# A change to a kernel

A Trainium2 kernel in Tile. Each change is traced through the code before it is run; then its result is given, and at the end why.

## The inputs

From the reference program:

~~~python
D_MODEL = 1024
BATCH = 1
SEQ = 256
DEPTH = 2
GRID_W = 64
CTX_LEN = 256
N_MOD = 9
RMS_EPS = 1e-6
GN_EPS = 1e-6
D_FF = 2816
NA_HEADS = 8
NA_HEAD_DIM = 64
NA_WIDTH = NA_HEADS * NA_HEAD_DIM
WIN_R = 8
WIN_C = 16
HY_WIDTH = D_MODEL - NA_WIDTH
HY_BANDS = 8
HY_EMB = 1 + 2 * HY_BANDS
HY_ORDER = 64
HY_TARGET = 1e-2
HY_FAST_PCT = 0.3
HY_SLOW_PCT = 1.5
EVEN_IN = 3 * NA_WIDTH + 3 * HY_WIDTH
EVEN_CAT = NA_WIDTH + HY_WIDTH
RET_HEADS = 4
RET_KEY_DIM = D_MODEL // RET_HEADS
RET_VAL_DIM = 2 * RET_KEY_DIM
RET_QK = RET_HEADS * RET_KEY_DIM
RET_V = RET_HEADS * RET_VAL_DIM
RET_IN = 2 * RET_QK + 2 * RET_V
RET_CHUNK = 128
ROPE_BASE = 10000.0
DEPTH_2 = 1
HEAD_DIM = 64
MIX_WIDTH = D_MODEL
N_HEADS = MIX_WIDTH // HEAD_DIM
N_HEADS_B = N_HEADS // 4
N_HEADS_A = N_HEADS - N_HEADS_B
WIDTH_A = N_HEADS_A * HEAD_DIM
WIDTH_B = N_HEADS_B * HEAD_DIM
DILATED_PATTERNS = ((128, 1), (512, 4), (2048, 16))
DIL_BLOCK = 128
MOBA_BLOCK = 256
MOBA_TOPK = 3
MOBA_QCHUNK = 64
def setup_inputs(seed=0):
    out = dict(first_inputs(seed))
    for name, value in second_inputs(seed + 1).items():
        if name != "x":
            out[name + "_2"] = value
    return out
def setup_inputs(seed=0):
    import zlib
    import numpy as np
    out = dict(_drawn_inputs(seed))
    spreads = {}
    factors = {'na_q_gain': 8.0,
     'na_k_gain': 8.0,
     'na_rpb': 8.0,
     'hy_conv_b': 8.0,
     'hy_fb1': 6.974,
     'hy_fb2': 6.078,
     'hy_fb3': 5.008,
     'hy_freq': 8.0,
     'g_out_b_2': 3.424,
     'g_cross_2': 8.0,
     'g_mem_2': 8.0,
     'g_ffn2_2': 3.884}
    for name, (base, spread) in spreads.items():
        noise = np.random.default_rng([zlib.crc32(name.encode()), seed]).standard_normal(out[name].shape)
        drawn = base * np.exp(spread * noise) if base else spread * noise
        out[name] = jnp.asarray(drawn.astype(out[name].dtype))
    for name, factor in factors.items():
        out[name] = (out[name] * factor).astype(out[name].dtype)
    return out
~~~

## The kernel

This version passes the check below. Parts that the changes do not touch are left out, as marked.

~~~python
from contextlib import ExitStack, nullcontext
from functools import partial
import numpy as np
import concourse.bass as bass
import concourse.tile as tile
from concourse import bacc as _bacc
from concourse import mybir
from concourse._compat import with_exitstack
FT = mybir.dt.float32
FR = mybir.dt.float32r
AF = mybir.ActivationFunctionType
OP = mybir.AluOpType
AX = mybir.AxisListType.X
S = 256
D = 1024
KT = 8
FF = 2816
NFF = 22
EPS = 1e-6
NEG = -1e30
GROUPS = ((0, 8), (8, 16), (16, 22))
def tables():
# ... lines 23 to 45 left out
    t["t_const"] = np.concatenate([
        np.eye(128),
        np.full((128, 1), 1 / 1024), np.full((128, 1), 1 / 768), np.full((128, 1), 1 / 256),
        np.tile(np.eye(32, 2), (4, 1))], 1)
    return {k: np.ascontiguousarray(v, dtype=np.float32) for k, v in t.items()}
def by_rows(a):
    return np.concatenate([a[..., :128, :128], a[..., 128:, :]], -1)
# ... lines 53 to 67 left out
def weights(a):
    def cut(w, n):
        k, m = w.shape
        return w.reshape(k // 128, 128, m // n, n).transpose(2, 1, 0, 3).reshape(m // n, 128, k // 128 * n)
    def cols(w, *spans):
        return np.concatenate([w[:, i:j] for i, j in spans], 1)
    out = {}
# ... lines 75 to 91 left out
WEIGHTS = ("ffn_a_in", "ffn_a_out", "ffn_b_in", "ffn_b_out", "even_in", "even_out", "ret_in", "ret_out", "w_ffn1_gu_2",
           "w_ffn1_down_2", "w_in_2", "w_out_2", "w_cq_2", "w_ckv_2", "w_co_2", "w_ffn2_gu_2", "w_ffn2_down_2")
LOW = -100
T5 = 8
VEC = (("c", 16), ("bmod0", 72), ("bmod1", 72), ("norm", 48), ("ffn1", 8), ("mix", 8), ("out_a", 6), ("out_b", 2),
       ("cross", 8), ("mem", 8), ("ffn2", 8), ("final", 8), ("convw", 36), ("convb", 12), ("hyd", 4), ("qk", 2),
       ("hyb", 4))
VECS = sum(n for _, n in VEC)
def layouts(a):
    cols = lambda *ks: np.concatenate([a[k].reshape(-1, 128).T for k in ks], 1)
# ... lines 102 to 107 left out
    v["qk"] = np.tile(np.concatenate([a["na_q_gain"], a["na_k_gain"]]).T, (2, 1))
# ... lines 109 to 115 left out
class Kernel:
    def __init__(self, ctx, tc, d):
        self.tc, self.nc, self.d = tc, tc.nc, d
        nc = self.nc
        self.cp = ctx.enter_context(tc.tile_pool(name="cp", bufs=1))
        self.stp = ctx.enter_context(tc.tile_pool(name="stp", bufs=6))
        self.wp = ctx.enter_context(tc.tile_pool(name="wp", bufs=11))
        self.hp = ctx.enter_context(tc.tile_pool(name="hp", bufs=16))
        self.gp = ctx.enter_context(tc.tile_pool(name="gp", bufs=20))
        self.fp = ctx.enter_context(tc.tile_pool(name="fp", bufs=8))
        self.tp = ctx.enter_context(tc.tile_pool(name="tp", bufs=2))
        self.mp = ctx.enter_context(tc.tile_pool(name="mp", bufs=1))
        self.ap = ctx.enter_context(tc.tile_pool(name="accp", bufs=2))
        self.sp = ctx.enter_context(tc.tile_pool(name="sp", bufs=4))
        self.pp = ctx.enter_context(tc.tile_pool(name="pp", bufs=2, space=bass.MemoryType.PSUM))
        self.dp = ctx.enter_context(tc.tile_pool(name="dp", bufs=1, space=bass.MemoryType.DRAM))
        cst = self.cp.tile([128, 133], FT, name="cst")
        nc.sync.dma_start(cst, d["t_const"])
        vec = self.cp.tile([128, VECS], FT, name="vec")
# ... lines 135 to 143 left out
        self.mhalf = self.cp.tile([128, 16], FT, name="mhalf")
        nc.gpsimd.memset(self.mhalf, -0.5)
        self.x = [self.cp.tile([128, 512], FT, name=f"x{k}") for k in range(KT)]
# ... lines 147 to 151 left out
        self.rate = 0
    def settle(self):
        if self.later:
            self.later.pop(0)()
    def fill(self, n=1):
        for _ in range(min(n, len(self.queue))):
            self.queue.pop(0)()
    def ps(self, tag):
        return self.pp.tile([128, 512], FT, name="p" + tag, tag="p" + tag)
    def t(self, tag, dt=FT, bufs=2):
        return self.tp.tile([128, 512], dt, name="t" + tag, tag="t" + tag, bufs=bufs)
    def g(self, dt=FT):
        return self.gp.tile([128, 512], dt, name="g", tag="g")
    def f(self, dt=FT):
        return self.fp.tile([128, 512], dt, name="f", tag="f")
    def h(self, dt=FT):
        return self.hp.tile([128, 512], dt, name="h", tag="h")
    def small(self, n, tag="n"):
        bufs = 6 if tag == "l" else 4
        return self.sp.tile([128, 16], FT, name="s" + tag, tag="s" + tag, bufs=bufs)[:, :n]
    def split(self, src, hi, lo):
        self.nc.scalar.activation(hi, src, AF.Copy)
        self.nc.vector.tensor_sub(lo, src, hi.bitcast(FT))
    def pair(self, alloc, n):
        if n == 512:
            return alloc(FR), alloc(FR)
        a = alloc(FR)
        return a[:, :256], a[:, 256:]
    def stage(self):
        return self.stp.tile([128, 1024], FT, name="st", tag="st")
    def w(self, dt=FR):
        return self.wp.tile([128, 1024], dt, name="w", tag="w")
    def wide(self, *srcs):
        n = sum(src.shape[-1] for src in srcs)
        st, o = self.stage()[:, :n], 0
        for src in srcs:
            self.nc.sync.dma_start(st[:, o:o + src.shape[-1]], src)
            o += src.shape[-1]
        pair = self.w()[:, :n], self.w()[:, :n]
        self.split(st, *pair)
        return pair
    def wblock(self, src, n=128):
        return [t.rearrange("p (k n) -> p k n", n=n) for t in self.wide(src)]
    def wblocks(self, w, b0):
        return [self.wblock(w[b]) for b in (b0, b0 + 1)]
    def wblocks_at(self, w, cg):
        return self.wblocks(w, 2 * cg)
    def mm3(self, out, lh, ll, rh, rl, start, stop):
        mm = self.nc.tensor.matmul
        mm(out, ll, rh, start=start, stop=False, skip_group_check=True)
        mm(out, lh, rl, start=False, stop=False, skip_group_check=True)
        return mm(out, lh, rh, start=False, stop=stop, skip_group_check=True)
    def mm4(self, out, lhsT, rhs, start=True, stop=True):
        return self.nc.tensor.matmul(out, lhsT, rhs, start=start, stop=stop, skip_group_check=True)
    def vectors(self):
# ... lines 207 to 209 left out
        self.gain = {k: v[k] for k in ("ffn1", "mix", "out_a", "out_b", "cross", "mem", "ffn2", "final")}
        self.convw = v["convw"].rearrange("p (a n) -> p a n", a=3)
        self.convb, self.hyd, self.hyb = v["convb"], v["hyd"], v["hyb"]
        self.cs = self.cp.tile([128, 8, 32], FT, name="cs")
        nc.gpsimd.memset(self.cs, 0.0)
        nc.scalar.activation(self.cs[:, :, 0:2], v["c"].rearrange("p (s k) -> p k s", s=2), AF.Silu)
        self.modv = [self.cp.tile([128, 72, 2], FT, name=f"modv{l}") for l in range(2)]
        self.modA = [self.cp.tile([128, 3, 8, 2], FT, name=f"modA{l}") for l in range(2)]
        self.gate = [self.cp.tile([128, 3, 8, 2], FT, name=f"gate{l}") for l in range(2)]
        self.half = self.cp.tile([128, 1], FT, name="half")
        nc.gpsimd.memset(self.half, 0.5)
        self.one = self.cp.tile([128, 1], FT, name="one")
        nc.gpsimd.memset(self.one, 1.0)
        self.qkg = self.cp.tile([128, 2], FT, name="qkg")
        nc.vector.tensor_scalar(self.qkg[:, 0:1], v["qk"][:, 0:1], 0.125, None, op0=OP.mult)
        nc.vector.tensor_scalar(self.qkg[:, 1:2], v["qk"][:, 1:2], 1.0, None, op0=OP.mult)
    def spread_c(self):
        nc = self.nc
        self.cb = [self.cp.tile([128, 1024], FT, name=f"cb{s}") for s in range(2)]
        for t, k in zip(self.cb, ("c", "c_ctx")):
            src = self.d[k]
            nc.sync.dma_start(t, bass.AP(tensor=src.tensor, offset=src.offset, ap=[[0, 128], [1, 1024]]))
            nc.scalar.activation(t, t, AF.Silu)
    def mod_steps(self, l, chs):
        return [partial(self.mod_part, l, ch, b) for ch in chs for b in range(8)]
    def mod_part(self, l, ch, b):
        nc = self.nc
        S = 1 if l == 1 and ch >= 5 else 2
        v = self.modv[l][:, 8 * ch:8 * ch + 8, :S]
        n = 8 * ch + b
        st = self.stage()
        nc.sync.dma_start(st, self.d["l_mod"][72 * l + n - 16])
        with self.tc.high_priority(LOW):
            for s in range(S):
                nc.vector.tensor_tensor_reduce(
                    out=self.mp.tile([128, 1024], mybir.dt.bfloat16, name="junk", tag="junk"), in0=st, in1=self.cb[s], scale=1.0,
# ... lines 246 to 255 left out
    def sq_add(self, key, src, first):
        nc = self.nc
        n = src.shape[-1]
        if first:
            self.acc[key] = self.ap.tile([128, 256], FT, name="acc", tag="acc")
            nc.scalar.activation(self.acc[key][:, :n], src, AF.Square)
        else:
            q = self.t("3")[:, :n]
            nc.scalar.activation(q, src, AF.Square)
            nc.vector.tensor_add(self.acc[key][:, :n], self.acc[key][:, :n], q)
    def rstd_sums(self, key, width):
        nc = self.nc
        acc = self.acc.pop(key)
        pb = self.ps("d")
        for u in range(2):
            self.mm4(pb[:, 256 + u:257 + u], acc[:, 128 * u:128 * u + 128], self.inv[width])
        ms = self.small(2)
        nc.vector.tensor_scalar(ms, pb[:, 256:258], EPS, None, op0=OP.add)
        rs = self.small(2)
        nc.gpsimd.tensor_tensor(rs, ms, self.mhalf[:, :2], op=OP.pow)
        return rs, pb
    def rstd_spread(self, rs, pb):
        for u in range(2):
            self.nc.tensor.transpose(pb[:, 128 * u:128 * u + 128], rs[:, u:u + 1].to_broadcast([128, 128]), self.ident)
        return pb[:, :256]
    def rstd_rows(self, key, width):
        rs, pb = self.rstd_sums(key, width)
        return rs, self.rstd_spread(rs, pb)
    def load_rows(self, key, src):
        nc = self.nc
        st = [self.stage() for _ in range(2)]
# ... lines 287 to 297 left out
        return st
    def norm_apply(self, src, A, B, pb, hi, lo):
        nc = self.nc
        t = self.t("4")[:, :256]
        nc.vector.scalar_tensor_tensor(t, src, A, pb, op0=OP.mult, op1=OP.mult)
        if B is None:
            self.split(t, hi, lo)
        else:
            nc.scalar.activation(hi, t, AF.Identity, bias=B)
            nc.vector.scalar_tensor_tensor(lo, t, B, hi.bitcast(FT), op0=OP.add, op1=OP.subtract)
    def alloc_h(self, n):
        return [self.pair(self.h, n) for _ in range(KT)]
    def first_norm(self, wi):
        nc = self.nc
        w = self.d["l_mod0"]
        hs = self.alloc_h(512)
        ws = []
        def load(q):
            sv = []
            for k in range(KT):
                v = self.f() if q == 2 else self.g()
                nc.sync.dma_start(v, w[q, :, k])
                sv.append(v)
            return sv
        def product(q):
            pm[q] = self.ps("c")
            for k in range(KT):
                g = 32 * (k % 4)
                last = self.mm4(pm[q][g:g + 32, :], self.cs[:, k, :], svs[q][k], k < 4, k >= 4)
            return last
# ... lines 328 to 347 left out
        def part(k):
            for j in range(2):
                for p, i in zip(pss[j], range(2)):
                    wh, wl = ws[2 * (k // 4) + i]
                    o = 512 * j + 128 * (k % 4)
                    last = self.mm3(p, wh[:, o:o + 128], wl[:, o:o + 128], hs[k][0], hs[k][1], k == 0, k == KT - 1)
            return last
        def weights(k0):
            ks = slice(128 * k0, 128 * k0 + 512)
            ws.extend(self.wide(wi[b][:, ks], wi[b + 1][:, ks]) for b in (0, NFF))
# ... lines 358 to 362 left out
        pss = [(self.ps("a"), self.ps("b")) for _ in range(2)]
        pbs = [self.rstd_spread(self.rs.pop(("x", s)), self.ps("d")) for s in range(2)]
        pm = {}
        last = None
        def do(f, *a):
            nonlocal last
            with self.tc.issue_after(last.ins) if last else nullcontext():
                last = f(*a)
        for q in range(4):
# ... lines 372 to 380 left out
    def norm_mod(self, l, j, ns, alloc=None):
        hs = []
        alloc = alloc or (lambda: self.alloc_h(256 * ns))
        def part(s):
            if s >= ns:
                return []
            if not hs:
                hs.extend(alloc())
            sl = slice(256 * s, 256 * s + 256)
            hold = []
            def sums():
                hold.extend(self.rstd_sums(("x", s), 1024))
            def apply():
                pb = self.rstd_spread(*hold)
                for k in range(KT):
                    self.norm_apply(self.x[k][:, sl], self.modA[l][:, j, k, s:s + 1],
                                    self.modv[l][:, 24 * j + k, s:s + 1], pb, hs[k][0][:, sl], hs[k][1][:, sl])
            return [sums, apply]
        return hs, part
    def scaled(self, src, gain, hi, lo):
        nc = self.nc
        nc.scalar.activation(hi, src, AF.Copy, scale=gain)
        nc.vector.scalar_tensor_tensor(lo, src, gain, hi.bitcast(FT), op0=OP.mult, op1=OP.subtract)
    def late_rstd(self, key, width):
        rs, pb = self.rstd_rows(key, width)
        rb = self.g()[:, :256]
        self.nc.vector.tensor_copy(rb, pb)
        return rs, rb
    def norm_late(self, gain):
        hs = self.alloc_h(256)
        for k in range(KT):
            self.scaled(self.x[k][:, :256], gain[:, k:k + 1], *hs[k])
        out = []
        def sums():
            out.extend(self.rstd_sums(("x", 0), 1024))
        def spread():
            rb = self.g()[:, :256]
            self.nc.vector.tensor_copy(rb, self.rstd_spread(*out))
            out[1] = rb
        self.later = [sums, spread]
        return hs, out
    def load_x(self, s):
        nc = self.nc
        src = self.d["x"][0] if s == 0 else self.d["ctx"][0]
        st = self.load_rows(("x", s), src)
        sl = slice(256 * s, 256 * s + 256)
        for k in range(KT):
            pt = self.ps("ab"[k % 2])
            for u in range(2):
                nc.tensor.transpose(pt[:, 128 * u:128 * u + 128], st[u][:, 128 * k:128 * k + 128], self.ident)
            if k % 2:
                nc.scalar.activation(self.x[k][:, sl], pt[:, :256], AF.Copy)
            else:
                nc.vector.tensor_copy(self.x[k][:, sl], pt[:, :256])
    def residual(self, cg, s, pss, gate, final):
        nc = self.nc
        for i, p in enumerate(pss):
            c = 2 * cg + i
            xs = self.x[c][:, 256 * s:256 * s + 256]
            nc.vector.scalar_tensor_tensor(xs, p, gate(c, s), xs, op0=OP.mult, op1=OP.add)
            if final:
                self.sq_add(("x", s), xs, c == 0)
    def project_out(self, load, kts, rhs, ns, gate, final=True, after=None, tag="c"):
        def product(ws, cg, s0, n, pss, between=None):
            for c, (wh, wl) in enumerate(ws):
                for k in range(kts):
                    rh, rl = rhs(k)
                    self.mm3(pss[c][:, :n], wh[:, k, :], wl[:, k, :], rh[:, s0:s0 + n], rl[:, s0:s0 + n],
                             k == 0, k == kts - 1)
                if c == 0 and between:
                    between()
        split = ns == 2 and final
        for cg in range(1 if split else 4):
            ws = load(cg)
            self.fill(self.rate)
            pss = [self.ps(tag) for _ in range(2)]
            product(ws, cg, 0, 256 * ns, pss)
            for s in range(ns):
                self.residual(cg, s, [p[:, 256 * s:256 * s + 256] for p in pss], gate, final)
        if split:
            wss = []
            for cg in (1, 2, 3):
                wss.append(load(cg))
                if cg < 3:
                    self.fill(self.rate)
# ... lines 466 to 474 left out
        elif final and after:
            for f in after(0):
                f()
    def ffn(self, hs, wi, wo, ns, gate, rb=None, after=None, first=None):
        nc = self.nc
        n = 256 * ns
        down = None
        for gi, (f0, f1) in enumerate(GROUPS):
            crate = self.rates[gi][0] if self.rates else 0
            prod = []
            for c in range(f0, f1, 2):
                done = first if c == 0 else None
                if not done:
                    ws = [[self.wblock(wi[b + j]) for b in (c, NFF + c)] for j in range(2)]
                self.fill(crate)
                pss = done or [(self.ps("a"), self.ps("b")) for _ in range(2)]
                groups = [[0], [1]] if (ns == 2 and c == 0 and not done) else [list(range(ns))]
                prods = [self.pair(self.g, n) for _ in range(2)]
                if ns == 1 and c == 0:
                    for ks in (range(6), range(6, KT)):
                        for j in range(2):
                            for p, (wh, wl) in zip(pss[j], ws[j]):
                                for k in ks:
                                    self.mm3(p[:, :256], wh[:, k, :], wl[:, k, :], hs[k][0], hs[k][1],
                                             k == 0, k == KT - 1)
                                if (j, p is pss[j][0]) in ((0, False), (1, True)):
                                    self.settle()
                for segs in groups:
                    sl = slice(256 * segs[0], 256 * segs[-1] + 256)
                    for j in range(2):
                        for p, (wh, wl) in zip(pss[j], ws[j]) if not done and (ns == 2 or c) else ():
                            for k in range(KT):
                                self.mm3(p[:, sl], wh[:, k, :], wl[:, k, :], hs[k][0][:, sl], hs[k][1][:, sl],
                                         k == 0, k == KT - 1)
                            if j == 0 and segs == [0] and ns == 2:
                                self.settle()
                        s = self.t("1")
                        m = self.t("2")
                        if rb is None:
                            nc.scalar.activation(s[:, sl], pss[j][0][:, sl], AF.Silu)
                            nc.vector.tensor_mul(m[:, sl], s[:, sl], pss[j][1][:, sl])
                        else:
                            nc.vector.tensor_mul(s[:, sl], pss[j][0][:, sl], rb[1])
                            nc.scalar.activation(s[:, sl], s[:, sl], AF.Silu)
                            nc.vector.tensor_mul(m[:, sl], pss[j][1][:, sl], rb[1])
                            nc.vector.tensor_mul(m[:, sl], m[:, sl], s[:, sl])
                        self.split(m[:, sl], prods[j][0][:, sl], prods[j][1][:, sl])
                prod += prods
                if down:
                    self.rate = down[0]
                    down[1]()
                    down = None
            down = self.rates[gi][1] if self.rates else 0, partial(
                self.project_out, lambda cg, f0=f0, f1=f1: [self.wblock(wo[2 * cg + c][:, 128 * f0:128 * f1])
                                                            for c in range(2)],
                f1 - f0, lambda k, prod=prod: prod[k], ns, gate, final=f1 == NFF, after=after)
        self.rate = down[0]
        down[1]()
    def mod_gate(self, l, j):
        return lambda c, s: self.gate[l][:, j, c, s:s + 1]
    def hyena_filter(self):
# ... lines 536 to 561 left out
        add, sub = [], []
# ... lines 563 to 579 left out
        self.spec = self.dp.tile([4, 128, 512], FT, name="spec")
# ... lines 581 to 588 left out
    def spectrum(self, p, cs, r, src, even):
        for i in range(2):
            o = 256 * r + 128 * i
            self.mm4(p, cs[:, o:o + 128], src[i], i == 0, i == 1)
            if i == 0:
                self.nc.scalar.activation(even, p, AF.Copy)
    def upper(self, r, even, p):
        if r == 0:
            self.nc.vector.scalar_tensor_tensor(even, even, 2.0, p, op0=OP.mult, op1=OP.subtract)
        else:
            self.nc.vector.scalar_tensor_tensor(even, even, -2.0, p, op0=OP.mult, op1=OP.add)
    def proj_tok(self, hs, w, units, evac, tags="a"):
        ws = [self.wblock(w[:, 1024 * i:1024 * i + 1024], 512) for i in range(4)]
        for u in units:
            p = self.ps(tags[u % len(tags)])
            us = slice(128 * u, 128 * u + 128)
            if u == 1:
                self.settle()
            for k in range(KT):
                if u == 0 and k == 4:
                    self.settle()
                wh, wl = ws[k // 2]
                self.mm3(p, hs[k][0][:, us], hs[k][1][:, us], wh[:, k % 2], wl[:, k % 2], k == 0, k == KT - 1)
            evac(u, p)
    def proj_feat(self, hs, w, b0, sl, evac):
        for j, (wh, wl) in enumerate(self.wblocks(w, b0)):
            p = self.ps("a")
            for k in range(KT):
                self.mm3(p[:, sl], wh[:, k, :], wl[:, k, :], hs[k][0][:, sl], hs[k][1][:, sl], k == 0, k == KT - 1)
            evac(j, p[:, sl])
    def proj_pair(self, hs, w, items):
        ws = [self.wblocks(w, b0) for b0, _ in items]
        ps = [[self.ps(t)[:, :256] for _ in range(2)] for t in "ab"]
        for ks in (range(6), range(6, KT)):
            for i in range(2):
                for j, (wh, wl) in enumerate(ws[i]):
                    for k in ks:
                        self.mm3(ps[i][j], wh[:, k, :], wl[:, k, :], *hs[k], k == 0, k == KT - 1)
                    if k < 6 and i + j == 1:
                        self.settle()
        for i, (_, evac) in enumerate(items):
            for j in range(2):
                evac(j, ps[i][j])
    def even_mixer(self, hs):
        nc, d = self.nc, self.d
        w, wt = d["wf_even_in"], d["wt_even_in"]
        qT = [self.g() for _ in range(4)]
        kT = [self.g() for _ in range(4)]
        vt = [self.g() for _ in range(4)]
        pend = []
        def qk_evac(dst, gi):
            def f(u, p):
                if len(pend) == 3:
                    pend.pop(0)()
                q = self.t("1")
                nc.scalar.activation(q, p, AF.Square)
                ss = self.small(8, "q")
                nc.vector.tensor_reduce(ss, q.rearrange("p (h e) -> p h e", h=8), axis=AX, op=OP.add)
                nc.vector.tensor_scalar(ss, ss, 1.0 / 64, EPS, op0=OP.mult, op1=OP.add)
                rs = self.small(8, "q")
                nc.gpsimd.tensor_tensor(rs, ss, self.mhalf[:, :8], op=OP.pow)
                n = self.t("5", bufs=T5)
                nc.vector.tensor_tensor(n.rearrange("p (h e) -> p h e", h=8), p.rearrange("p (h e) -> p h e", h=8),
                                        rs[:, :, None].to_broadcast([128, 8, 64]), op=OP.mult)
                pend.append(lambda: turn(dst, gi, u, n))
            return f
        def turn(dst, gi, u, n):
            pt = self.ps("d")
            for j in range(4):
                nc.tensor.transpose(pt[:, 128 * j:128 * j + 128], n[:, 128 * j:128 * j + 128], self.ident)
            for j in range(4):
                nc.vector.tensor_scalar(dst[j][:, 128 * u:128 * u + 128], pt[:, 128 * j:128 * j + 128],
                                        self.qkg[:, gi:gi + 1], None, op0=OP.mult)
        def v_evac(u, p):
            nc.scalar.activation(vt[u], p, AF.Copy)
        self.proj_tok(hs, wt[2], range(4), v_evac)
        self.proj_tok(hs, wt[0], range(4), qk_evac(qT, 0), tags="ab")
        self.proj_tok(hs, wt[1], range(4), qk_evac(kT, 1), tags="ab")
        x0, z = {}, {}
        def conv(ch, p):
            i, j = divmod(ch, 4)
            c = self.t("2") if i == 2 else self.f()
            nc.scalar.activation(c, p, AF.Identity, scale=self.convw[:, 1, ch:ch + 1], bias=self.convb[:, ch:ch + 1])
            for s in range(2):
                a = 256 * s
                nc.vector.scalar_tensor_tensor(c[:, a + 1:a + 256], p[:, a:a + 255], self.convw[:, 0, ch:ch + 1],
                                               c[:, a + 1:a + 256], op0=OP.mult, op1=OP.add)
                nc.vector.scalar_tensor_tensor(c[:, a:a + 255], p[:, a + 1:a + 256], self.convw[:, 2, ch:ch + 1],
                                               c[:, a:a + 255], op0=OP.mult, op1=OP.add)
            return c
        full = slice(0, 512)
        keep = {}
        def x1_evac(j, p):
            keep[j] = conv(4 + j, p)
        def v2_evac(j, p):
            v = conv(8 + j, p)
            z[j] = keep[j]
            nc.vector.tensor_mul(z[j], v, z[j])
        def x0_evac(j, p):
            x0[j] = conv(j, p)
        def project(b0, evac, jp):
            self.proj_feat(hs, w, b0 + 2 * jp, full, lambda j, p: evac(2 * jp + j, p))
        project(4, x1_evac, 0)
        while pend:
            pend.pop(0)()
        cat = {}
        heads = [(hh, slice(64 * hh, 64 * hh + 64)) for hh in range(2)]
        def lat_pair(j):
# ... lines 697 to 731 left out
            return po
        def ctx_pair(j, po):
            PTs = []
            ps = [self.ps("b").rearrange("p (a n) -> p a n", a=2) for _ in range(2)]
# ... lines 736 to 776 left out
        def forward(s):
# ... lines 778 to 789 left out
            Y = []
# ... lines 791 to 829 left out
    def decay_consts(self):
# ... lines 831 to 837 left out
        ab = self.small(8, "l")
        nc.vector.tensor_tensor(ab, lg, neg, op=OP.min)
# ... lines 840 to 842 left out
        nc.gpsimd.tensor_tensor(e, base, ab, op=OP.pow)
# ... lines 844 to 857 left out
        mn = self.small(8, "l")
        nc.vector.tensor_scalar(mn, lg, 0.0, None, op0=OP.min)
        self.lg = self.cp.tile([128, 24], FT, name="lg")
# ... lines 861 to 863 left out
    def retention(self, hs, after):
        nc, d = self.nc, self.d
        w, wt, wo = d["wf_ret_in"], d["wt_ret_in"], d["wf_ret_out"]
        both, lat = slice(0, 512), slice(0, 256)
# ... lines 868 to 873 left out
        nc.sync.dma_start(ij, d["t_ij"].rearrange("(a p) n -> p a n", p=128))
        def rotate(dst, p, j, scale):
            sw = self.t("1")[:, :256]
            nc.scalar.activation(sw[0:64], p[64:128], AF.Copy)
            nc.scalar.activation(sw[64:128], p[0:64], AF.Copy)
            nc.vector.scalar_tensor_tensor(dst, p, scale, rope[0][:, j, :], op0=OP.mult, op1=OP.mult)
            nc.vector.scalar_tensor_tensor(sw, sw, scale, rope[1][:, j, :], op0=OP.mult, op1=OP.mult)
            nc.vector.tensor_add(dst, dst, sw)
        def project_q(h):
            q = self.f().rearrange("p (a n) -> p a n", a=2)
            def q_evac(j, p):
                rotate(q[:, j, :], p, j, 1.0)
            self.proj_feat(hs, w, 2 * h, lat, q_evac)
            return q
        def project_k(h):
            k = [self.f() for _ in range(2)]
            def k_evac(j, p):
                rotate(k[j][:, :256], p[:, :256], j, 0.0625)
                nc.scalar.activation(k[j][:, 256:], p[:, 256:], AF.Copy, scale=0.0625)
            self.proj_feat(hs, w, 8 + 2 * h, both, k_evac)
            return k
        def project_v(h):
            v = [(self.g(FR), self.g(FR)) for _ in range(4)]
            def v_evac(u, p):
                self.split(p, *v[u])
            self.proj_tok(hs, wt[h], range(4), v_evac)
            return v
        def project_g(h):
            gs = [self.f() for _ in range(2)]
            def g_evac(u, p):
                nc.scalar.activation(gs[u], p, AF.Silu)
            self.proj_tok(hs, wt[4 + h], range(2), g_evac)
            return gs
# ... lines 907 to 937 left out
        def values(sd, v, gs):
            ys = []
            for qt in range(2):
# ... lines 941 to 949 left out
                ve = self.small(1, "q")
                nc.vector.tensor_scalar(ve, mv[:, 1:2], EPS, None, op0=OP.add)
                rs = self.small(1, "q")
                nc.gpsimd.tensor_tensor(rs, ve, self.mhalf[:, :1], op=OP.pow)
                y = self.t("5", bufs=T5)
                nc.vector.tensor_scalar(y, po, mv[:, 0:1], rs, op0=OP.subtract, op1=OP.mult)
                nc.vector.tensor_mul(y, y, gs[qt])
                ys.append(y)
            return ys
        def turn(ys):
            ch = [self.g(FR).rearrange("p (a n) -> p a n", a=2) for _ in range(2)]
            cl = [self.g(FR).rearrange("p (a n) -> p a n", a=2) for _ in range(2)]
            for qt in range(2):
                qs = slice(128 * qt, 128 * qt + 128)
                pt = self.ps("d").rearrange("p (b n) -> p b n", b=4)
                for b in range(4):
                    nc.tensor.transpose(pt[:, b, :], ys[qt][:, 128 * b:128 * b + 128], self.ident)
                for b in range(2):
                    self.split(pt[:, 2 * b:2 * b + 2, :], ch[b][:, :, qs], cl[b][:, :, qs])
            return ch, cl
        def out(h, ys):
            ch, cl = turn(ys)
            def load(cg):
                pair = [t.rearrange("p (c k n) -> p c k n", c=2, k=4) for t in self.wide(wo[h, cg])]
                return [[t[:, c] for t in pair] for c in range(2)]
            self.project_out(load, 4, lambda k: (ch[k // 2][:, k % 2, :], cl[k // 2][:, k % 2, :]),
                             1, self.mod_gate(1, 1), final=h == 3, after=after)
        q, gs = project_q(0), project_g(0)
        k, v = project_k(0), project_v(0)
        for h in range(4):
# ... lines 980 to 986 left out
                v, gs = project_v(h + 1), project_g(h + 1)
            if h == 2:
                late = ys
                continue
            if h == 3:
                out(2, late)
                self.norm_mem()
                self.mem_piece(0)
            out(h, ys)
    def mix(self, hs, norm):
        nc, d = self.nc, self.d
        w, wt = d["wf_w_in_2"], d["wt_w_in_2"]
        lat = slice(0, 256)
        qT = [self.g().rearrange("p (a n) -> p a n", a=2) for _ in range(4)]
        kT = [self.g().rearrange("p (a n) -> p a n", a=2) for _ in range(4)]
        vt = [[self.g() for _ in range(2)] for _ in range(2)]
        for i in range(4):
            def q_evac(j, p):
                nc.vector.scalar_tensor_tensor(qT[i][:, j, :], p, 0.125, norm[1], op0=OP.mult, op1=OP.mult)
            def k_evac(j, p):
                nc.vector.tensor_mul(kT[i][:, j, :], p, norm[1])
            items = (2 * i, q_evac), (8 + 2 * i, k_evac)
            if i == 0:
                self.proj_pair(hs, w, items)
            else:
                for b0, f in items:
                    self.proj_feat(hs, w, b0, lat, f)
        def v_evac(b):
            def f(u, p):
                nc.scalar.activation(vt[u][b], p, AF.Copy, scale=norm[0][:, u:u + 1])
            return f
        for b in range(2):
            self.proj_tok(hs, wt[b], range(2), v_evac(b))
        lca = self.g()
        nc.sync.dma_start(lca[:, :384], d["t_lca"])
        cat = []
        for i in range(8):
            po = self.ps("c")[:, :256]
            PTs = []
            bts, ps = [], [self.ps("b") for _ in range(2)]
            for hh in range(2):
                h = 2 * i + hh
                bt = self.h()
                nc.sync.dma_start(bt[:, :384], d["l_rel"][h])
                if h < 12:
                    nc.gpsimd.tensor_tensor(bt[:, :384], bt[:, :384], lca[:, :384], op=OP.add)
                bts.append(bt)
            for qs, ks, o in ((slice(0, 128), slice(0, 128), slice(0, 128)),
                              (slice(128, 256), slice(0, 256), slice(128, 384))):
                for hh in range(2):
                    hp = slice(64 * hh, 64 * hh + 64)
                    self.mm4(ps[hh][:, o], qT[i // 2][hp, i % 2, qs], kT[i // 2][hp, i % 2, ks])
            for p, bt in zip(ps, bts):
                s = self.t("4")
                mx = self.small(4, "a")
                sm = self.small(4, "a")
                for qt, (a, b) in enumerate(((0, 128), (128, 384))):
                    nc.vector.tensor_tensor_reduce(out=s[:, a:b], in0=p[:, a:b], in1=bt[:, a:b], scale=1.0,
                                                   scalar=-3e38, op0=OP.add, op1=OP.max, accum_out=mx[:, qt:qt + 1])
                nc.vector.tensor_scalar(mx[:, 2:4], mx[:, 0:2], -1.0, None, op0=OP.mult)
                for qt, (a, b) in enumerate(((0, 128), (128, 384))):
                    nc.scalar.activation(s[:, a:b], s[:, a:b], AF.Exp, bias=mx[:, 2 + qt:3 + qt],
                                         accum_out=sm[:, qt:qt + 1])
                nc.vector.reciprocal(sm[:, 2:4], sm[:, 0:2])
                for qt, (a, b) in enumerate(((0, 128), (128, 384))):
                    nc.vector.tensor_scalar(s[:, a:b], s[:, a:b], sm[:, 2 + qt:3 + qt], None, op0=OP.mult)
                pt = self.ps("d")
                for j in range(3):
                    nc.tensor.transpose(pt[:, 128 * j:128 * j + 128], s[:, 128 * j:128 * j + 128], self.ident)
                PT = self.t("5", bufs=T5)
                nc.scalar.activation(PT[:, :384], pt[:, :384], AF.Copy)
                PTs.append(PT)
            for u, o in ((0, 0), (1, 128)):
                for hh in range(2):
                    h = 2 * i + hh
                    self.mm4(po[64 * hh:64 * hh + 64, o:256], vt[u][h // 8][:, 64 * (h % 8):64 * (h % 8) + 64],
                             PTs[hh][:, 256 * u:256 + 128 * u], u == 0, u == 1)
            if i % 2 == 0:
                og = self.g()
            o = og[:, 256 * (i % 2):256 * (i % 2) + 256]
            nc.scalar.activation(o, po, AF.Copy)
            self.sq_add("oa" if i < 6 else "ob", o, i in (0, 6))
            cat.append(o)
        for i in self.pieces[:]:
            self.mem_piece(i)
        out, rbs = [], []
        for i in range(8):
            out.append(self.pair(self.h, 256))
            g0, n = ("out_a", i) if i < 6 else ("out_b", i - 6)
            self.scaled(cat[i], self.gain[g0][:, n:n + 1], *out[i])
        for key, width in (("oa", 768), ("ob", 256)):
            rbs.append(self.late_rstd(key, width)[1])
        w = d["wf_w_out_2"]
        for cg in range(4):
            for c, (wh, wl) in enumerate(self.wblocks(w, 2 * cg)):
                p = self.ps("c")
                for r0, r1, o in ((0, 6, 0), (6, 8, 256)):
                    for k in range(r0, r1):
                        self.mm3(p[:, o:o + 256], wh[:, k, :], wl[:, k, :], *out[k], k == r0, k == r1 - 1)
                xs = self.x[2 * cg + c][:, 0:256]
                for b in range(2):
# ... lines 1088 to 1091 left out
    def load_mem(self):
        nc, d = self.nc, self.d
        st = self.load_rows("mem", d["mem_2"][0])
        xm = [self.g().rearrange("p (a n) -> p a n", a=2) for _ in range(4)]
        for k in range(KT):
            pt = self.ps("d")
            for u in range(2):
                nc.tensor.transpose(pt[:, 128 * u:128 * u + 128], st[u][:, 128 * k:128 * k + 128], self.ident)
            nc.vector.tensor_copy(xm[k // 2][:, k % 2, :], pt[:, :256])
        self.xm = xm
    def norm_mem(self):
        xm = self.xm
        hs = self.alloc_h(256)
        pb = self.rstd_spread(self.rs.pop("mem"), self.ps("d"))
        for k in range(KT):
            self.norm_apply(xm[k // 2][:, k % 2, :], self.gain["mem"][:, k:k + 1], None, pb, *hs[k])
        self.mem = hs
        self.mk, self.mv, self.pieces = {}, {}, list(range(6))
    def mem_piece(self, i):
        nc = self.nc
        self.pieces.remove(i)
        if i < 4:
            self.mk[i] = self.f().rearrange("p (a n) -> p a n", a=2)
            def evac(j, p):
                nc.scalar.activation(self.mk[i][:, j, :], p, AF.Copy)
            self.proj_feat(self.mem, self.d["wf_w_ckv_2"], 2 * i, slice(0, 256), evac)
        else:
            for u in range(2):
                self.mv[u, i - 4] = self.f()
            def evac(u, p):
                nc.scalar.activation(self.mv[u, i - 4], p, AF.Copy)
            self.proj_tok(self.mem, self.d["wt_w_ckv_2"][i - 4], range(2), evac)
    def cross(self, hs, norm):
        nc, d = self.nc, self.d
        lat = slice(0, 256)
        cat = []
        qs = [self.g().rearrange("p (a n) -> p a n", a=2) for _ in range(4)]
        def q_evac(h):
            def f(j, p):
                nc.vector.scalar_tensor_tensor(qs[h][:, j, :], p, 0.0625, norm[1], op0=OP.mult, op1=OP.mult)
            return f
        def probs(h):
            q = qs[h]
            p = self.ps("b").rearrange("p (a n) -> p a n", a=2)
            for qt in range(2):
                for j in range(2):
                    self.mm4(p[:, qt, :], q[:, j, 128 * qt:128 * qt + 128], self.mk[h][:, j, :], j == 0, j == 1)
            mx = self.small(2, "a")
            nc.vector.tensor_reduce(mx, p, axis=AX, op=OP.max, negate=True)
            s = self.t("4").rearrange("p (a n) -> p a n", a=2)
            sm = self.small(4, "a")
            for qt in range(2):
                nc.scalar.activation(s[:, qt, :], p[:, qt, :], AF.Exp, bias=mx[:, qt:qt + 1],
                                     accum_out=sm[:, qt:qt + 1])
            nc.vector.reciprocal(sm[:, 2:4], sm[:, 0:2])
            for qt in range(2):
                nc.vector.tensor_scalar(s[:, qt, :], s[:, qt, :], sm[:, 2 + qt:3 + qt], None, op0=OP.mult)
            return s
        def values(h, s):
            pt = self.ps("d").rearrange("p (a n) -> p a n", a=2)
            for qt in range(2):
                for k in range(2):
                    nc.tensor.transpose(pt[:, k, 128 * qt:128 * qt + 128], s[:, qt, 128 * k:128 * k + 128], self.ident)
            PT = self.t("5", bufs=T5).rearrange("p (a n) -> p a n", a=2)
            nc.scalar.activation(PT, pt, AF.Copy)
            for j in range(2):
                po = self.ps("a")[:, :256]
                for k in range(2):
                    o = 256 * (h % 2) + 128 * j
                    self.mm4(po, self.mv[k, h // 2][:, o:o + 128], PT[:, k, :], k == 0, k == 1)
                r = self.pair(self.g, 256)
                self.split(po, *r)
                cat.append(r)
        self.proj_pair(hs, d["wf_w_cq_2"], [(0, q_evac(0)), (2, q_evac(1))])
        prev = None
        for h in range(4):
            if h < 2:
                self.proj_feat(hs, d["wf_w_cq_2"], 2 * h + 4, lat, q_evac(h + 2))
            s = probs(h)
            if h:
                values(h - 1, prev)
            prev = s
        values(3, prev)
        return cat
    def finish(self):
        nc = self.nc
        ot = [[self.g() for _ in range(2)] for _ in range(2)]
        pts = {}
        for k in range(KT):
            t = self.t("4")[:, :256]
            nc.scalar.activation(t, self.x[k][:, :256], AF.Copy, scale=self.gain["final"][:, k:k + 1])
            for u in range(2):
                if k % 4 == 0:
                    pts[u, k // 4] = self.ps("a" if u else "b")
                nc.tensor.transpose(pts[u, k // 4][:, 128 * (k % 4):128 * (k % 4) + 128], t[:, 128 * u:128 * u + 128],
                                    self.ident)
        rs, _ = self.rstd_rows(("x", 0), 1024)
        for b in range(2):
            for u in range(2):
                if u:
                    nc.scalar.activation(ot[u][b], pts[u, b], AF.Copy, scale=rs[:, u:u + 1])
                else:
                    nc.vector.tensor_scalar(ot[u][b], pts[u, b], rs[:, u:u + 1], None, op0=OP.mult)
                nc.sync.dma_start(self.d["out"][0, 128 * u:128 * u + 128, 512 * b:512 * b + 512], ot[u][b])
def phases(K):
    d = K.d
# ... lines 1198 to 1203 left out
    K.rates = ((3, 1), (4, 1), (5, 1))
# ... lines 1205 to 1207 left out
    K.queue += K.mod_steps(0, (8,)) + [K.decay_consts] + K.mod_steps(1, range(9))
    cat = K.even_mixer(h1)
    h2, f2 = K.norm_mod(0, 2, 2, lambda: [(K.h(FR), K.f(FR)) for _ in range(KT)])
    K.rate = 0
    K.project_out(partial(K.wblocks_at, d["wf_even_out"]), 8, lambda k: cat[k], 2, K.mod_gate(0, 1), after=f2, tag="a")
    K.rates = ((3, 1), (3, 1), (3, 1))
    h3, f3 = K.norm_mod(1, 0, 2)
    K.ffn(h2, d["wf_ffn_b_in"][0], d["wf_ffn_b_out"][0], 2, K.mod_gate(0, 2), after=f3)
    h4, f4 = K.norm_mod(1, 1, 2)
    K.ffn(h3, d["wf_ffn_a_in"][1], d["wf_ffn_a_out"][1], 2, K.mod_gate(1, 0), after=f4)
    assert not K.queue
    K.rates = ()
    h5, f5 = K.norm_mod(1, 2, 1)
    K.retention(h4, f5)
    K.mem_piece(1)
    K.mem_piece(2)
    K.ffn(h5, d["wf_ffn_b_in"][1], d["wf_ffn_b_out"][1], 1, K.mod_gate(1, 2))
    block2(K)
def block2(K):
    d = K.d
    half = lambda c, s: K.half
    one = lambda c, s: K.one
    hs, norm = K.norm_late(K.gain["ffn1"])
    K.ffn(hs, d["wf_w_ffn1_gu_2"], d["wf_w_ffn1_down_2"], 1, half, norm)
    hs, norm = K.norm_late(K.gain["mix"])
    K.mix(hs, norm)
    hs, norm = K.norm_late(K.gain["cross"])
    cat = K.cross(hs, norm)
    K.project_out(partial(K.wblocks_at, d["wf_w_co_2"]), 8, lambda k: cat[k], 1, one)
    hs, norm = K.norm_late(K.gain["ffn2"])
    K.ffn(hs, d["wf_w_ffn2_gu_2"], d["wf_w_ffn2_down_2"], 1, half, norm)
    K.finish()
@with_exitstack
def body(ctx: ExitStack, tc, d):
    K = Kernel(ctx, tc, d)
    phases(K)
INPUTS = ("x", "c", "ctx", "c_ctx", "w_mod", "b_mod", "norm_gain", "ffn_a_in", "ffn_a_out", "ffn_b_in", "ffn_b_out",
# ... lines 1245 to 1249 left out
PACKED = ("w_mod", "b_mod", "norm_gain", "hy_conv_w", "hy_conv_b", "hy_bias", "g_out_a_2", "g_out_b_2", "g_ffn1_2",
          "g_mix_2", "g_cross_2", "g_mem_2", "g_ffn2_2", "g_final_2", "na_q_gain", "na_k_gain", "hy_fb1", "hy_fb2",
          "hy_fb3", "hy_freq")
def kernel(**inputs):
    import concourse.tile as _tile
    from concourse.bass_utils import run_bass_kernel_spmd as _run
    nc = _bacc.Bacc("TRN2", target_bir_lowering=False, num_devices=1, dynamic_dma_scratch_size=1024)
    arrays, d = {}, {}
    host = {name: np.ascontiguousarray(inputs[name]) for name in INPUTS}
# ... lines 1259 to 1262 left out
    for name, a in host.items():
        a = np.ascontiguousarray(a)
        arrays[f"in_{name}_dram"] = a
        d[name] = nc.dram_tensor(f"in_{name}_dram", a.shape, mybir.dt.from_np(a.dtype), kind="ExternalInput").ap()
    d["out"] = nc.dram_tensor("out_0_dram", (1, S, D), FT, kind="ExternalOutput").ap()
# ... lines 1268 to 1272 left out
~~~

## The check

Each version is built for the chip and then run in the instruction-level simulator with its race detector on. The run must end, and the outputs must be finite and agree with the reference within bounds. A version can fail by a data race, a semaphore race, a deadlock, NaN or inf, wrong values, a read of memory that it has not written, or a refusal by the build. The simulator fills memory that was never written with NaN and refuses most reads of bytes that still belong to an earlier tile. Tile gives a tile its slot at its first write; tiles of one tag take their slots in the order in which the code first writes them, while other ready work may be reordered; a deadlock over slots is found when the kernel is built.

## Change 1, to the kernel above

~~~diff
--- before.py
+++ after.py
@@ -406,7 +406,7 @@
         rb = self.g()[:, :256]
         self.nc.vector.tensor_copy(rb, pb)
         return rs, rb
-    def norm_late(self, gain):
+    def norm_late(self, gain, q=False):
         hs = self.alloc_h(256)
         for k in range(KT):
             self.scaled(self.x[k][:, :256], gain[:, k:k + 1], *hs[k])
@@ -414,8 +414,11 @@
         def sums():
             out.extend(self.rstd_sums(("x", 0), 1024))
         def spread():
-            rb = self.g()[:, :256]
-            self.nc.vector.tensor_copy(rb, self.rstd_spread(*out))
+            rb = self.g()[:, :512 if q else 256]
+            pb = self.rstd_spread(*out)
+            self.nc.vector.tensor_copy(rb[:, :256], pb)
+            if q:
+                self.nc.vector.tensor_scalar(rb[:, 256:], pb, 0.125, None, op0=OP.mult)
             out[1] = rb
         self.later = [sums, spread]
         return hs, out
@@ -996,56 +999,72 @@
     def mix(self, hs, norm):
         nc, d = self.nc, self.d
         w, wt = d["wf_w_in_2"], d["wt_w_in_2"]
-        lat = slice(0, 256)
-        qT = [self.g().rearrange("p (a n) -> p a n", a=2) for _ in range(4)]
-        kT = [self.g().rearrange("p (a n) -> p a n", a=2) for _ in range(4)]
         vt = [[self.g() for _ in range(2)] for _ in range(2)]
-        for i in range(4):
-            def q_evac(j, p):
-                nc.vector.scalar_tensor_tensor(qT[i][:, j, :], p, 0.125, norm[1], op0=OP.mult, op1=OP.mult)
-            def k_evac(j, p):
-                nc.vector.tensor_mul(kT[i][:, j, :], p, norm[1])
-            items = (2 * i, q_evac), (8 + 2 * i, k_evac)
-            if i == 0:
-                self.proj_pair(hs, w, items)
-            else:
-                for b0, f in items:
-                    self.proj_feat(hs, w, b0, lat, f)
-        def v_evac(b):
-            def f(u, p):
-                nc.scalar.activation(vt[u][b], p, AF.Copy, scale=norm[0][:, u:u + 1])
-            return f
-        for b in range(2):
-            self.proj_tok(hs, wt[b], range(2), v_evac(b))
         lca = self.g()
         nc.sync.dma_start(lca[:, :384], d["t_lca"])
-        cat = []
-        for i in range(8):
-            po = self.ps("c")[:, :256]
-            PTs = []
-            bts, ps = [], [self.ps("b") for _ in range(2)]
-            for hh in range(2):
-                h = 2 * i + hh
+        def bias(i):
+            bts = []
+            for h in (2 * i, 2 * i + 1):
                 bt = self.h()
                 nc.sync.dma_start(bt[:, :384], d["l_rel"][h])
                 if h < 12:
                     nc.gpsimd.tensor_tensor(bt[:, :384], bt[:, :384], lca[:, :384], op=OP.add)
                 bts.append(bt)
-            for qs, ks, o in ((slice(0, 128), slice(0, 128), slice(0, 128)),
-                              (slice(128, 256), slice(0, 256), slice(128, 384))):
-                for hh in range(2):
-                    hp = slice(64 * hh, 64 * hh + 64)
-                    self.mm4(ps[hh][:, o], qT[i // 2][hp, i % 2, qs], kT[i // 2][hp, i % 2, ks])
+            return bts
+        def v_evac(b):
+            def f(u, p):
+                nc.scalar.activation(vt[u][b], p, AF.Copy, scale=norm[0][:, u:u + 1])
+            return f
+        def first_v():
+            ws = [self.wblock(wt[0][:, 1024 * i:1024 * i + 1024], 512) for i in range(4)]
+            ps = [self.ps(t) for t in "ab"]
+            for ks in (range(6), range(6, KT)):
+                for u in range(2):
+                    us = slice(128 * u, 128 * u + 128)
+                    for k in ks:
+                        wh, wl = ws[k // 2]
+                        self.mm3(ps[u], hs[k][0][:, us], hs[k][1][:, us], wh[:, k % 2], wl[:, k % 2], k == 0,
+                                 k == KT - 1)
+                    if k < 6:
+                        self.settle()
+            for u in range(2):
+                v_evac(0)(u, ps[u])
+        def project(i):
+            p = self.ps("a")
+            for j, b in enumerate((8 + i, i)):
+                wh, wl = self.wblock(w[b])
+                for k in range(KT):
+                    self.mm3(p[:, 256 * j:256 * j + 256], wh[:, k, :], wl[:, k, :], *hs[k], k == 0, k == KT - 1)
+            t = self.t("1")
+            nc.vector.tensor_mul(t, p, norm[1])
+            own = [self.g(FR) for _ in range(2)]
+            swap = self.g(FR)
+            for hh, o in enumerate(own):
+                hp, op = slice(64 * hh, 64 * hh + 64), slice(64 - 64 * hh, 128 - 64 * hh)
+                nc.scalar.activation(o[hp], t[hp], AF.Copy)
+                nc.vector.tensor_sub(o[op], t[hp], o[hp].bitcast(FT))
+                cols = slice(256 * hh, 256 * hh + 256)
+                nc.sync.dma_start(swap[hp, cols].bitcast(FT), o[op, 0:256].bitcast(FT))
+                nc.sync.dma_start(swap[op, cols].bitcast(FT), o[hp, 0:256].bitcast(FT))
+            return own, swap
+        cat = []
+        def attend(i, own, swap, bts):
+            po = self.ps("c")[:, :256]
+            PTs = []
+            ps = [self.ps("b") for _ in range(2)]
+            for hh in range(2):
+                for q0, k1, o in ((256, 128, 0), (384, 256, 128)):
+                    for n, keys in enumerate((own[hh][:, 0:k1], swap[:, 256 * hh:256 * hh + k1])):
+                        self.mm4(ps[hh][:, o:o + k1], own[hh][:, q0:q0 + 128], keys, n == 0, n == 1)
             for p, bt in zip(ps, bts):
                 s = self.t("4")
-                mx = self.small(4, "a")
+                mn = self.small(2, "a")
                 sm = self.small(4, "a")
                 for qt, (a, b) in enumerate(((0, 128), (128, 384))):
-                    nc.vector.tensor_tensor_reduce(out=s[:, a:b], in0=p[:, a:b], in1=bt[:, a:b], scale=1.0,
-                                                   scalar=-3e38, op0=OP.add, op1=OP.max, accum_out=mx[:, qt:qt + 1])
-                nc.vector.tensor_scalar(mx[:, 2:4], mx[:, 0:2], -1.0, None, op0=OP.mult)
+                    nc.vector.tensor_tensor_reduce(out=s[:, a:b], in0=p[:, a:b], in1=bt[:, a:b], scale=-1.0,
+                                                   scalar=3e38, op0=OP.add, op1=OP.min, accum_out=mn[:, qt:qt + 1])
                 for qt, (a, b) in enumerate(((0, 128), (128, 384))):
-                    nc.scalar.activation(s[:, a:b], s[:, a:b], AF.Exp, bias=mx[:, 2 + qt:3 + qt],
+                    nc.scalar.activation(s[:, a:b], s[:, a:b], AF.Exp, bias=mn[:, qt:qt + 1], scale=-1.0,
                                          accum_out=sm[:, qt:qt + 1])
                 nc.vector.reciprocal(sm[:, 2:4], sm[:, 0:2])
                 for qt, (a, b) in enumerate(((0, 128), (128, 384))):
@@ -1062,11 +1081,22 @@
                     self.mm4(po[64 * hh:64 * hh + 64, o:256], vt[u][h // 8][:, 64 * (h % 8):64 * (h % 8) + 64],
                              PTs[hh][:, 256 * u:256 + 128 * u], u == 0, u == 1)
             if i % 2 == 0:
-                og = self.g()
-            o = og[:, 256 * (i % 2):256 * (i % 2) + 256]
+                cat.append(self.g())
+            o = cat[-1][:, 256 * (i % 2):256 * (i % 2) + 256]
             nc.scalar.activation(o, po, AF.Copy)
             self.sq_add("oa" if i < 6 else "ob", o, i in (0, 6))
-            cat.append(o)
+        bts = [bias(i) for i in range(3)]
+        first_v()
+        qk = [project(i) for i in range(2)]
+        for i in range(8):
+            if i + 2 < 8:
+                qk.append(project(i + 2))
+            attend(i, *qk[i], bts[i])
+            if i + 3 < 8:
+                bts.append(bias(i + 3))
+            if i == 1:
+                self.proj_tok(hs, wt[1], range(2), v_evac(1))
+        cat = [c[:, 256 * i:256 * i + 256] for c in cat for i in range(2)]
         for i in self.pieces[:]:
             self.mem_piece(i)
         out, rbs = [], []
@@ -1229,7 +1259,7 @@
     one = lambda c, s: K.one
     hs, norm = K.norm_late(K.gain["ffn1"])
     K.ffn(hs, d["wf_w_ffn1_gu_2"], d["wf_w_ffn1_down_2"], 1, half, norm)
-    hs, norm = K.norm_late(K.gain["mix"])
+    hs, norm = K.norm_late(K.gain["mix"], True)
     K.mix(hs, norm)
     hs, norm = K.norm_late(K.gain["cross"])
     cat = K.cross(hs, norm)
~~~

### Trace

1. Hunks in order.
- `norm_late` gains `q`; `rb` ("g" tag) becomes 512 wide, with `rb[:, 256:] = 0.125 * pb`.
- `mix`: `qT`/`kT` removed. New `bias` ("h" tiles), `first_v` (PSUM "a", "b"), `project` (PSUM "a", t"1", three FR "g" tiles, two SBUF-to-SBUF DMAs per head), `attend` (FR score matmuls into PSUM "b").
- Softmax changes from max to negated min.
- `cat` holds whole "g" tiles and is re-sliced afterwards.
- New driver loop: bias three ahead, project two ahead.
- `block2` passes `True` for the mix norm only.

2. Is `norm` ready before use? `self.later = [sums, spread]`. In `first_v`, with `ks = range(6)`, `k` ends at 5 for u=0 and u=1, so `settle()` runs twice: `sums`, then `spread`. With `ks = range(6, 8)`, k=7 and nothing settles. `v_evac(0)` reads `norm[0]` = `rs` and `project` reads `norm[1]` = `rb`, both after that. `rs` is tag "sn" with 4 slots, last read at `proj_tok` after i=1; no other "sn" tile is written until `late_rstd`. `sums` uses PSUM "d", apart from the open groups in "a" and "b".

3. `project` values. j=0 takes `w[8+i]` (keys) into `p[:, 0:256]`; j=1 takes `w[i]` (queries) into `p[:, 256:512]`. The old code used blocks `2i+j` and `8+2i+j` for pair `2i+j`, which is the same mapping. The second group's start clears the bank's bits, but the first group has already finished (k=7), and the Trainium skill page "PSUM — Partial Sum Buffer" states that only bits are cleared, not data. `t = p * norm[1]`: keys take rstd, queries 0.125·rstd, both operands [128,512], one from PSUM. The scaling matches the old evacuations.

4. The split. For hh=0: hp=0:64, op=64:128; for hh=1: hp=64:128, op=`slice(0, 64)`. `o[hp]` = hi and `o[op]` = t[hp] − hi = lo, over all 512 columns. Both inputs of `tensor_sub` start at hp, so they share a quadrant; only the output starts 64 partitions away. The Trainium skill page "VectorE: DVE Perf Modes" restricts the start partitions of the two SBUF inputs, and counts an output in another quadrant only as a reason to hold the instruction. All 128 partitions of `own[hh]` are written before the swap DMAs and the matmuls read it.

5. The swap DMAs. `swap[hp, cols]` receives k_lo and `swap[op, cols]` receives k_hi. hh=0 fills columns 0:256 on both halves, hh=1 fills 256:512. Both sides are bitcast to FT, so no cast is needed on the sync queue; the Trainium skill page "DMA: Bandwidth & Descriptors" says a float32r destination would cast, and the bitcast avoids that. Tile orders the DMAs after the ScalarE and VectorE writes. Open question: `swap` is a float32r tile written as FT by DMA and then read by a matmul as FR. In the printed code every other FR matmul operand is written by an engine with FR output (`split`, `scaled`, `norm_apply`, and `project` itself for `own`). Whether the builder demands that, the Trainium skill does not say. The bytes copied were themselves produced as FR outputs. This stays a risk of refusal, not a finding.

6. Score matmuls. lhsT is `own[hh][:, 256:384]` or `[:, 384:512]`, the query tokens 0:128 and 128:256. n=0 contracts over 128 partitions: q_hi·k_hi on hp plus q_lo·k_lo on op. n=1 against `swap`: q_hi·k_lo on hp plus q_lo·k_hi on op. The sum is the full product. Outputs: `ps[hh][:, 0:128]` with keys 0:128 and `ps[hh][:, 128:384]` with keys 0:256, as before. For hh=1 the `swap` columns are 256:384 and 256:512, in range. Each group closes (n=1) before the next start in that bank. Both operands are FR, and the free sizes 128 and 256 fit a bank.

7. Softmax. With `scale=-1.0`, s = −(p+bt), and the accumulator with `min` seeded at 3e38 gives mn = −max, if the scale is applied before the reduction. Exp computes exp(−s + mn) = exp(x − max). If the accumulator took the unscaled sum instead, mn would be min(x), −1e30 or lower for masked rows, and all exps would be 0, giving inf. The printed lines do not define the order; the seed 3e38 with `out` as the scaled value reads as a reduction over `out`. Masked entries give s=+1e30 or +2e30 and exp→0. Tag "sa": `mn`, `sm` per head, 4 slots, each released within its head.

8. "g" slots (20). Live in the loop: `vt` 4 (two until i=1), `lca`, `rb`: 6. Trip 0: `qk[0..2]` 9, `cat` 1, vt 2 → 14. Trip 1: project(3) while `qk[1..3]` live: 9 + 4 + cat[0] = 14. Trip 5: `qk[5..7]` 9 + 6 + cat 3 = 18; `lca` is last read at bias(5), after trip 2, so 17. The cat tile at trip 6 comes with `qk[6..7]` only. The previous `rb` is dead after the ffn, and `xm` after `norm_mem`. The slot comes from the free pool at first write, and the peak is under 20.

9. "h" slots (16). `alloc_h(256)` gives one tile per k: `hs` 8. `self.mem` has 8 more, and they stay live until `mem_piece` of all six pieces has run. Pieces 0, 1, 2 run before block 2; pieces 3, 4, 5 run in `for i in self.pieces[:]` after the attention loop, unless the left-out lines 980 to 986 or 1198 to 1207 take them, which precede `norm_mem`. So `self.mem` holds 8 slots through the loop, and `hs` + `mem` = 16: the pool is full on entry to `mix`.

10. How did the old code fit `bt = self.h()`? All projections, including both `proj_tok` calls, came before the attention loop, so the eight `hs` tiles were released and `bt` took their slots. That agrees with `bufs=16`. Check of intermediates: `h5` (8 tiles) plus `mem` also make 16, and `h4` (16 tiles at n=512) is last read at project_v/g(3), before `norm_mem`. The counts are consistent.

11. New code. `bias(0..2)` needs six "h" tiles while `hs` and `mem` hold all 16. A slot frees only when an `hs[k]` tile is last read, which is in project(7) at trip 5, or a `mem` tile after the loop. Can project(7) run without attend(0)? attend(0) reads `bts[0]`, so it is blocked. Each `project` writes three "g" tiles that only `attend` releases. Without any attend: lca, rb, vt 2 = 4, and project(0..2) add 9. The next "g" first write in code order is `cat[0]` in attend(0), then project(3)'s `own`. Tiles of one tag are first written in code order, so project(3)'s `own` cannot be written before `cat[0]`, which needs attend(0). Even ignoring order, 8×3 = 24 exceeds 20. `t"1"` (2 slots) and PSUM "a" (2 slots) then stop the matmuls by about project(6), short of project(7). The memory pieces cannot go first either: they need PSUM "a" tiles written after project(7)'s in code order, and pieces 4, 5 read all of `mem`. The cycle: `bt` waits for an "h" slot → project(7) → attend(0) → `bt`.

12. Remaining places. Re-sliced `cat` gives eight 256-wide views in pair order, matching `cat[i]`. `vt[u][1]` is first read at i=4 (h=8), after its write at i=1. No pool grows.

13. Weighing. The "h" slot cycle of steps 9 to 11 holds on every schedule and is found at build, during scheduling. A refusal over the DMA-written FR tile (step 5) is only possible and is not shown by any printed line. The forecast is a deadlock over slots.

Verdict before the run: it deadlocks (chance of passing: 6 in 100).

### Result

The version deadlocked.

~~~text
DeadlockException: Deadlock detected!
Tile h_18893 (needed by I-18894, InstDMACopy from kernel.py::1009) is waiting for a slot of tag 'h' (without tag= or offset=, a tile's tag is its name) of pool 'hp' (bufs=16); all of that tag's slots are held by h_13794, h_13795, h_13796, h_13797, h_13798, h_13799, h_13800, h_13801, h_18863, h_18864, h_18865, h_18866, h_18867, h_18868, h_18869, h_18870.
Tile pb_19353 (needed by I-19355, InstMatmult from kernel.py::205) is waiting for a slot of tag 'pb' (without tag= or offset=, a tile's tag is its name) of pool 'pp' (bufs=2); all of that tag's slots are held by pb_19222, pb_19223.
Tile pa_19485 (needed by I-19492, InstMatmult from kernel.py::201) is waiting for a slot of tag 'pa' (without tag= or offset=, a tile's tag is its name) of pool 'pp' (bufs=2); all of that tag's slots are held by pa_19433, pa_19459.
Tile w_19780 (needed by I-19782, InstTensorTensor from kernel.py::174) is waiting for a slot of tag 'w' (without tag= or offset=, a tile's tag is its name) of pool 'wp' (bufs=11); all of that tag's slots are held by w_19488, w_19489, w_19518, w_19519, w_19620, w_19621, w_19650, w_19651, w_19749, w_19750, w_19779.
Tile st_20176 (needed by I-20177, InstDMACopy from kernel.py::188) is waiting for a slot of tag 'st' (without tag= or offset=, a tile's tag is its name) of pool 'stp' (bufs=6); all of that tag's slots are held by st_19777, st_19877, st_19907, st_20104, st_20110, st_20170.
If the tiles on a line above must be live at the same time, raise bufs= for their tag or give some of them another tag.
  line 1298, in kernel: with _tile.TileContext(nc) as tc:
~~~

## Trying a fix

Steps 9 to 11 found this. `h_18893` is the first `bt`, its DMA at line 1009; `h_13794` to `h_13801` are `self.mem`, `h_18863` to `h_18870` the new `hs`. The bias tiles need a pool outside `hp`; `fp` keeps three tiles of `self.mk` here, leaving five slots.

~~~diff
--- before.py
+++ after.py
@@ -1006,5 +1006,5 @@
             bts = []
             for h in (2 * i, 2 * i + 1):
-                bt = self.h()
+                bt = self.f()
                 nc.sync.dma_start(bt[:, :384], d["l_rel"][h])
                 if h < 12:
~~~

The bias no longer waits for `project(7)`. Three groups ask for six "f" tiles against five free slots, but the sixth waits only for `attend(0)` to read the first, and `attend(0)` does not need it. After the loop `mem_piece` takes five slots again. A left-out holder of "f" looks unlikely; the larger risk is that the first fault hid a refusal of the DMA-written `swap` operand. Passing is more likely than not. Chance of passing: 77 in 100.

The patched version passed the check.

The pass confirms that "f" slots break the cycle, though the patched version was not run on a chip. The patch cures the fault. It gives up part of the look-ahead: each `bias` from `bias(2)` on has its second tile wait for a slot. "The bias tiles need a pool outside `hp`" is false: releasing `self.mem` before `mix` would leave 8 + 6 = 14 of 16 slots in use. That no left-out line holds "f" was a guess.

## Why change 1 failed

A slot is freed only after its tile's last use (for `hs` and `self.mem`, a read), so a tile can never get a slot when the release of every slot of its tag depends on that same tile's reader. The counts come from the code, and the message's held slots agree. Before the change, every reader of `hs` stood ahead of the first `bt`; interleaving `project` with `attend` removed that protection. The wait order could not be met on any schedule.

On a chip. The build stops while the instructions are being ordered, so no program exists and nothing reaches a chip.

The trace in hindsight. The forecast of a deadlock was right, and steps 9 to 11 decided it.

Step 8's 14 for trip 1 is right. Its 14 for trip 0 counts `qk[0]` and `cat[0]` together, but `cat[0]` is first written after the last read of `qk[0]`, so the count there is 9 + 2 + 2 = 13. Its 18, then 17, for trip 5 is too high: `vt[u][0]` is last read at i=3 (h=7), so the count in code order is 9 + 2 + 1 + 3 = 15. The peak in code order is 16, at `project(4)` (9 + 4 + 2 + 1) and again at `project(5)` (9 + 4 + 1 + 2), so its conclusion, under 20, stands.

Step 11's "by about project(6)" is too late. The two "a" tiles of `self.proj_tok(hs, wt[1], range(2), v_evac(1))` come between `project(3)` and `project(4)`, and their evacuations into `vt[u][1]` must wait behind `cat[0]` in the "g" order, so `project(4)` already lacks a PSUM "a" slot. The cycle is the same.

The lines doubted in steps 5 and 7 stand unchanged in the patched version, so the build and the simulator accept both.

To carry over. When a change interleaves a producer loop with its consumer, count for each tag the tiles still live at every new allocation, including tiles whose last reader was deferred past the loop, and where no slot is free, check that at least one is released without the waiting tile's readers.
